# A change to a kernel

A Trainium2 kernel in Tile for eight cores. Each change is traced through the code before it is run; then its result is given, and at the end why.

## The inputs

From the reference program:

~~~python
D_MODEL = 1024
BATCH = 1
SEQ = 512
DEPTH = 1
DEC_BATCH = 1
DEC_SEQ = 1024
PAST_LEN = 128
N_FOURIER_GROUPS = 4
FOURIER_GROUP_DIM = 128
FOURIER_WIDTH = N_FOURIER_GROUPS * FOURIER_GROUP_DIM
N_RET_HEADS = 8
RET_QK_DIM = 64
RET_V_DIM = 128
RET_QK_WIDTH = N_RET_HEADS * RET_QK_DIM
RET_V_WIDTH = N_RET_HEADS * RET_V_DIM
CHUNK = 128
ROPE_THETA = 10000.0
D_FF = 2816
CONV_WIDTH = 3
NORM_EPS = 1e-6
GN_EPS = 1e-5
IN_SPLITS = [FOURIER_WIDTH, RET_QK_WIDTH, RET_QK_WIDTH, RET_V_WIDTH, RET_V_WIDTH, D_MODEL, D_MODEL]
IN_WIDTH = sum(IN_SPLITS)
kernel_name = "hybrid_fnet_retention_convglu_encoder"
_drawn_inputs = setup_float32
def setup_float32(seed: int = 0) -> dict:
    key = jax.random.key(0)
    ks = jax.random.split(key, 16)
    f32 = jnp.float32
    gamma0 = 1.0 - 2.0 ** (-5.0 - np.arange(N_RET_HEADS, dtype=np.float32))
    logit0 = jnp.asarray(np.log(gamma0 / (1.0 - gamma0)).astype(np.float32))
    decay_logit = logit0[None, None, :] + 0.05 * jax.random.normal(ks[7], (DEPTH, 2, N_RET_HEADS), f32)
    return {
        "x_prompt": jax.random.normal(ks[0], (BATCH, SEQ, D_MODEL), f32),
        "x_sample": jax.random.normal(ks[1], (DEC_BATCH, DEC_SEQ, D_MODEL), f32),
        "norm1_g": 1.0 + 0.02 * jax.random.normal(ks[2], (DEPTH, D_MODEL), f32),
        "w_in": jax.random.normal(ks[3], (DEPTH, D_MODEL, IN_WIDTH), f32) * D_MODEL ** -0.5,
        "w_four_proj": jax.random.normal(ks[4], (DEPTH, FOURIER_WIDTH, D_MODEL), f32) * FOURIER_WIDTH ** -0.5,
        "w_ret_proj": jax.random.normal(ks[5], (DEPTH, RET_V_WIDTH, D_MODEL), f32) * RET_V_WIDTH ** -0.5,
        "w_out": jax.random.normal(ks[6], (DEPTH, D_MODEL, D_MODEL), f32) * D_MODEL ** -0.5,
        "ret_decay_logit": decay_logit,
        "norm2_g": 1.0 + 0.02 * jax.random.normal(ks[8], (DEPTH, D_MODEL), f32),
        "w_up": jax.random.normal(ks[9], (DEPTH, D_MODEL, 2 * D_FF), f32) * D_MODEL ** -0.5,
        "conv_w": jax.random.normal(ks[10], (DEPTH, CONV_WIDTH, D_FF), f32) * CONV_WIDTH ** -0.5,
        "conv_b": 0.01 * jax.random.normal(ks[11], (DEPTH, D_FF), f32),
        "w_down": jax.random.normal(ks[12], (DEPTH, D_FF, D_MODEL), f32) * D_FF ** -0.5,
        "final_norm_g": 1.0 + 0.02 * jax.random.normal(ks[13], (D_MODEL,), f32),
    }
def setup_float32(seed=0):
    import zlib
    import numpy as np
    out = dict(_drawn_inputs(seed))
    spreads = {}
    factors = {'norm1_g': 3.409, 'norm2_g': 4.077, 'conv_b': 23.395, 'final_norm_g': 7.509}
    for name, (base, spread) in spreads.items():
        noise = np.random.default_rng([zlib.crc32(name.encode()), seed]).standard_normal(out[name].shape)
        drawn = base * np.exp(spread * noise) if base else spread * noise
        out[name] = __import__('jax').numpy.asarray(drawn.astype(out[name].dtype))
    for name, factor in factors.items():
        out[name] = (out[name] * factor).astype(out[name].dtype)
    return out
def setup_inputs():
    return {k: jnp.asarray(v).astype(jnp.bfloat16) for k, v in setup_float32(0).items()}
~~~

## The kernel

This version passes the check below. Lines that stand in the diff are not repeated here, as marked.

~~~python
import math
import ml_dtypes
import numpy as np
import concourse.bass as bass
import concourse.tile as tile
from concourse import mybir
from concourse.libnrt import (
    PhysicalAddress,
    get_dma_mask_from_physical,
    logical_to_physical_core_id,
)
BF = mybir.dt.bfloat16
F32 = mybir.dt.float32
I32 = mybir.dt.int32
AF = mybir.ActivationFunctionType
OP = mybir.AluOpType
AX = mybir.AxisListType
NCOL = 1542
PB = 2
SB = 516
def input_shard_spec():
    return {"ret_decay_logit": (None, None, ("core_a", "core_b", "hbm"))}
def _tables():
    t = {}
# ... lines 25 to 33 stand in the diff
        tab = np.stack([np.cos(a), -np.sin(a)], 0).reshape(2, k, 128, n)
        return tab.transpose(2, 0, 1, 3).astype(ml_dtypes.bfloat16)
    t["fs"] = seq(512)
    t["fp"] = seq(256)
    p1 = 2 * np.pi * np.arange(512) / 1024
    p2 = 2 * np.pi * np.arange(256) / 512
    tw = np.concatenate(
        [np.cos(p1).reshape(4, 128), np.cos(p2).reshape(2, 128), np.sin(p1).reshape(4, 128), np.sin(p2).reshape(2, 128)], 0
    )
    t["tw"] = tw.T.astype(np.float32)
    a = 2 * np.pi * ((np.arange(128)[:, None] * np.arange(128)[None, :]) % 128) / 128
    cc, ss = np.cos(a) / math.sqrt(128), np.sin(a) / math.sqrt(128)
    t["ch"] = np.concatenate(
        [cc[:, :64], ss[:, :64], cc[:, 64:], ss[:, 64:]], 1
    ).astype(ml_dtypes.bfloat16)
    j = np.arange(128)[:, None].astype(np.float64)
    i = np.arange(128)[None, :].astype(np.float64)
    eq = np.where(j < 64, i + 1, 128 - i)
    pos = np.concatenate([eq, np.maximum(i - j, 0), np.maximum(j - i, 0), 127 - j, j, t.pop("tw")], 1)
    t["pos"] = pos.astype(np.float32)
    t["pair"] = (np.equal.outer(np.arange(128) % 64, np.arange(128) % 64) / 1024).astype(np.float32)
    t["id"] = np.eye(128).astype(ml_dtypes.bfloat16)
    return t
def _a2a_masks(src_phys, dst_phys):
    taken = 0
    out = {}
    order = sorted(range(8), key=lambda r: bin(get_dma_mask_from_physical(src_phys, dst_phys[r])).count("1"))
    for r in order:
        free = get_dma_mask_from_physical(src_phys, dst_phys[r]) & ~taken
        es = [e for e in range(16) if free >> e & 1][:2]
        assert len(es) == 2
        m = sum(1 << e for e in es)
        taken |= m
        out[r] = m
    return out
def kernel(tc: tile.TileContext, ins: dict, outs: list) -> None:
    nc = tc.nc
    tabs = {k: nc.inline_tensor(v, name="tab_" + k) for k, v in _tables().items()}
    x_p, x_s = ins["x_prompt"], ins["x_sample"]
    w_in = ins["w_in"]
    pid = nc.partition_id()
    with (
        tc.sbuf_pool(name="big", bufs=1) as big,
        tc.psum_pool(name="ps", bufs=1) as ps,
    ):
        A1, A2, BB, CC = 0, 49408, 49408 + 90112, 49408 + 90112 + 49152
        cnt = [0]
        def at(off, shape, dt, name):
            return big.tile(shape, dt, name=name, offset=off)
        class Bump:
            def __init__(self, off, end):
                self.off, self.end = off, end
            def __call__(self, shape, dt, name):
                n = int(np.prod(shape[1:])) * mybir.dt.size(dt)
                n = (n + 31) // 32 * 32
                t = at(self.off, shape, dt, name)
                self.off += n
                assert self.off <= self.end, (name, self.off, self.end)
                return t
        def mm(shape=(128, 512)):
            cnt[0] += 1
            return ps.tile(list(shape), F32, name=f"mm{cnt[0]}", tag="mm", bufs=5)
        def tr():
            cnt[0] += 1
            return ps.tile([128, 8, 128], BF, name=f"tr{cnt[0]}", tag="tr", bufs=3)
        c = Bump(CC, CC + 24128)
        ident = c([128, 128], BF, "ident")
        ones = c([128, 128], BF, "ones")
        vecs = c([128, 128], F32, "vecs")
        xo = c([128, 8, 196], BF, "xo")
        uo = c([128, 8, 196], BF, "uo")
        sgr = c([128, 8, 196], BF, "sgr")
        ta = c([128, 8, 196], BF, "ta")
# ... lines 107 to 115 stand in the diff
        a = Bump(A2, A2 + 90112)
        o_raw = a.off
        wf = a([128, 8, 128], BF, "wf")
        wqk = a([128, 8, 128], BF, "wqk")
        wv = a([128, 8, 128], BF, "wv")
        qq = at(o_raw, [128, 12, 128], BF, "qq")
        zk = at(o_raw + 3072, [128, 12, 128], BF, "zk")
        o_t = a.off
        wfT = a([128, 8, 128], BF, "wfT")
# ... lines 125 to 143 stand in the diff
        proj = a([128, 12, 384], BF, "proj")
        qkT = a([128, 3, 8, 128], BF, "qkT")
        qfbT = a([128, 12, 128], BF, "qfbT")
        sT = a([128, 12, 128], BF, "sT")
        S = a([128, 12, 128], F32, "S")
        Sb = a([128, 12, 128], BF, "Sb")
        o_osq = a.off
        osq = [a([128, 4, 128], BF, f"osq{i}") for i in range(2)]
        sqs = at(o_osq, [128, 1024], BF, "sqs")
        rtok = [a([128, 4, 128], BF, f"rtok{i}") for i in range(2)]
        ybuf = a([64, NCOL], BF, "ybuf")
        rbuf = a([128, NCOL], BF, "rbuf")
        wg = [at(BB + 8192 * i, [128, 8, 512], BF, f"wg{i}") for i in range(6)]
        wfour = at(A1 + 24672, [128, 4, 1024], BF, "wfour")
        wret = at(A1 + 24672 + 8192, [128, 8, 1024], BF, "wret")
        wout = at(A1, [128, 8, 1024], BF, "wout")
        sc = nc.scalar
        sy = nc.sync
# ... lines 162 to 168 stand in the diff
            gp.memset(rbuf[:, lo:hi], 0.0)
# ... lines 170 to 175 stand in the diff
        sc.dma_start(out=wf[:], in_=w_k[:, :, bass.ds((pid // 2) * 128, 128)])
        sc.dma_start(out=wqk[:, :, 0:64], in_=w_k[:, :, bass.ds(pid * 64 + 512, 64)])
        sc.dma_start(out=wqk[:, :, 64:128], in_=w_k[:, :, bass.ds(pid * 64 + 1024, 64)])
        sc.dma_start(out=wv[:], in_=w_k[:, :, bass.ds(pid * 128 + 1536, 128)])
        sy.dma_start(out=ident[:], in_=tabs["id"][:, :])
        for i in range(3):
            sy.dma_start(out=xt[i][:], in_=x_s[0, 128 * i : 128 * (i + 1), :])
        sy.dma_start(out=chn[:], in_=tabs["ch"][:, bass.ds((pid % 2) * 128, 128)])
        for i in range(3, 5):
            sy.dma_start(out=xt[i][:], in_=x_s[0, 128 * i : 128 * (i + 1), :])
        sy.dma_start(out=pos[:], in_=tabs["pos"][:, :])
        for i in range(5, 8):
            sy.dma_start(out=xt[i][:], in_=x_s[0, 128 * i : 128 * (i + 1), :])
        sy.dma_start(out=rope[:], in_=tabs["rope"][:, :, :])
        for i in range(4):
            sy.dma_start(out=xt[8 + i][:], in_=x_p[0, 128 * i : 128 * (i + 1), :])
        sy.dma_start(out=wg[0][:], in_=w_k[:, :, 2560:3072])
        sy.dma_start(out=fsT[:], in_=tabs["fs"][:, :, :, :])
        sy.dma_start(out=wg[1][:], in_=w_k[:, :, 3072:3584])
        sy.dma_start(out=fpT[:], in_=tabs["fp"][:, :, :, :])
        sy.dma_start(out=vrows[8:16, :], in_=ins["norm2_g"][0].rearrange("(k p) -> k p", p=128))
        sy.dma_start(out=vrows[16:82, :], in_=ins["conv_w"][0].flatten().rearrange("(k p) -> k p", p=128))
# ... lines 198 to 206 stand in the diff
            y0 = ti.bitcast(F32)
            src = y0
            for _ in range(2):
                ve.tensor_tensor(out=t, in0=src, in1=src, op=OP.mult)
                ve.scalar_tensor_tensor(out=t, in0=t, scalar=-0.5, in1=v, op0=OP.mult, op1=OP.mult)
                ve.scalar_tensor_tensor(out=y, in0=t, scalar=1.5, in1=src, op0=OP.add, op1=OP.mult)
                src = y
        g1 = vecs[:, 104:112]
        g2 = vecs[:, 8:16]
        lgx = small[:, 0:2]
        lab = small[:, 2:4]
        lg = small[:, 4:6]
        lgq = small[:, 6:7]
        kd = small[:, 7:9]
        g128 = small[:, 9:10]
        ve.tensor_copy(out=lgx, in_=lgb[:])
        ve.tensor_scalar(out=lab, in0=lgx, scalar1=-1.0, scalar2=None, op0=OP.mult)
        ve.tensor_tensor(out=lab, in0=lab, in1=lgx, op=OP.min)
        sc.activation(out=lab, in_=lab, func=AF.Exp)
        sc.activation(out=lab, in_=lab, func=AF.Ln, bias=1.0)
        ve.scalar_tensor_tensor(out=lg, in0=lgx, scalar=0.0, in1=lab, op0=OP.min, op1=OP.subtract)
        ve.tensor_copy(out=lgq[0:64], in_=lg[0:64, 0:1])
        ve.tensor_copy(out=lgq[64:128], in_=lg[64:128, 1:2])
        sc.activation(out=g128, in_=lgq, func=AF.Exp, scale=128.0)
        def decay():
            sc.activation(out=qdec[:], in_=pos[:, 0:128], func=AF.Exp, scale=lgq)
            ve.tensor_scalar(out=dtm[:], in0=pos[:, 128:256], scalar1=lg[:, 0:1], scalar2=None, op0=OP.mult)
            ve.scalar_tensor_tensor(
                out=dtm[:], in0=pos[:, 256:384], scalar=lg[:, 1:2], in1=dtm[:], op0=OP.mult, op1=OP.add
            )
            sc.activation(out=dmat[:], in_=dtm[:], func=AF.Exp)
# ... lines 238 to 243 stand in the diff
            ve.tensor_copy(out=g1, in_=vp[:, 0, 0:8])
            wp = tr()
            for k in range(8):
                pe.transpose(wp[:, k, :], wf[:, k, :], ident[:])
            ve.tensor_copy(out=wfT[:], in_=wp[:])
            for half in range(2):
                wm = mm()
                for k in range(4):
                    pe.matmul(
                        wm[:, 128 * k : 128 * (k + 1)], lhsT=wfT[:, 4 * half + k, :], rhs=chn[:], start=True, stop=True
                    )
                ve.tensor_tensor(
                    out=wall[:, 4 * half : 4 * half + 4, 0:128],
                    in0=wm[:].rearrange("p (k n) -> p k n", k=4),
# ... lines 258 to 281 stand in the diff
            for k in range(8):
                pe.transpose(p[:, k, :], xt[t][:, 128 * k : 128 * (k + 1)], ident[:])
            sc.activation(out=sqs[:], in_=xt[t][:], func=AF.Square, accum_out=ssq[:, t : t + 1])
            ve.tensor_copy(out=xT[:, :, coff[t] : coff[t] + 128], in_=p[:])
        def rst(lo, hi):
            ve.tensor_scalar(
                out=ssq[:, lo:hi], in0=ssq[:, lo:hi], scalar1=1.0 / 1024, scalar2=1e-6, op0=OP.mult, op1=OP.add
            )
            q0, q1 = next(scr), next(scr)
            newton(rstd[:, lo:hi], ssq[:, lo:hi], small[:, q0 : q0 + 4], small[:, q1 : q1 + 4].bitcast(I32))
        def project(t):
            p = mm()
            for k in range(8):
                pe.matmul(
                    p[:, 0:384], lhsT=xT[:, k, coff[t] : coff[t] + 128], rhs=wall[:, k, :], start=k == 0, stop=k == 7
                )
            sc.activation(out=proj[:, t, :], in_=p[:, 0:384], func=AF.Copy, scale=rstd[:, t : t + 1])
        rcnt = [0]
# ... lines 300 to 320 stand in the diff
            for i in range(4):
                pe.transpose(p[:, i, :], qq[:, t0 + i, :], ident[:])
            for i in range(4):
                pe.transpose(p[:, 4 + i, :], zk[:, t0 + i, :], ident[:])
            g = t0 // 4
            sc.activation(out=qkT[:, g, :, :], in_=p[:], func=AF.Copy)
            ve.tensor_tensor(
                out=qfbT[:, t0 : t0 + 4, :], in0=qkT[:, g, 0:4, :],
                in1=qdec[:].unsqueeze(1).to_broadcast([128, 4, 128]), op=OP.mult,
            )
            s = mm()
            for i in range(4):
                pe.matmul(s[:, 128 * i : 128 * (i + 1)], lhsT=qkT[:, g, 4 + i, :], rhs=qkT[:, g, i, :], start=True, stop=True)
            ve.tensor_tensor(
                out=sT[:, t0 : t0 + 4, :], in0=s[:].rearrange("p (t n) -> p t n", t=4),
                in1=dmat[:].unsqueeze(1).to_broadcast([128, 4, 128]), op=OP.mult,
            )
        def ret_states(t0, n):
            kvs = []
# ... lines 340 to 360 stand in the diff
            ocnt[0] += 1
            o = mm()
            for i in range(4):
                t = t0 + i
                sl = o[:, 128 * i : 128 * (i + 1)]
# ... lines 366 to 375 stand in the diff
            p = tr()
            for i in range(4):
                pe.transpose(p[:, i, :], rtok[u][:, i, :], ident[:])
            sc.activation(
                out=rbuf[:, coff[t0] : coff[t0] + 512], in_=p[:, 0:4, :].rearrange("p t n -> p (t n)"), func=AF.Copy, scale=0.5
            )
        def fourier(t0, n, tab, l0, s0):
            h = n // 2
            f0 = proj[:, t0 : t0 + h, 0:128]
            f1 = proj[:, t0 + h : t0 + n, 0:128]
            lc, ls = lhsC[:, l0 : l0 + h, :], lhsS[:, l0 : l0 + h, :]
            ve.tensor_tensor(out=lc[:, :, 0:64], in0=f0[:, :, 0:64], in1=f1[:, :, 0:64], op=OP.add)
            ve.tensor_tensor(out=ls[:, :, 0:64], in0=f0[:, :, 64:128], in1=f1[:, :, 64:128], op=OP.add)
            o, m1, m2 = (ftm[:, i, 0:h, :] for i in range(3))
            gp.tensor_tensor(out=o, in0=f0, in1=f1, op=OP.subtract)
            ve.tensor_tensor(out=m1, in0=o, in1=tw[:, l0 : l0 + h].unsqueeze(2).to_broadcast([128, h, 128]), op=OP.mult)
            ve.tensor_tensor(out=m2, in0=o, in1=tw[:, 6 + l0 : 6 + l0 + h].unsqueeze(2).to_broadcast([128, h, 128]), op=OP.mult)
            ve.tensor_tensor(out=lc[:, :, 64:128], in0=m1[:, :, 0:64], in1=m2[:, :, 64:128], op=OP.subtract)
            ve.tensor_tensor(out=ls[:, :, 64:128], in0=m2[:, :, 0:64], in1=m1[:, :, 64:128], op=OP.add)
            p = mm()
            N = 64 * n
            for k in range(h):
                pe.matmul(p[:, 0:N], lhsT=lc[:, k, :], rhs=tab[:, 0, k, :], start=k == 0, stop=False)
                pe.matmul(p[:, 0:N], lhsT=ls[:, k, :], rhs=tab[:, 1, k, :], start=False, stop=k == h - 1)
# ... lines 400 to 420 stand in the diff
        for t in range(2, 4):
            xpose(t)
        rst(0, 4)
        gp.memset(zk[:, :, 0:64], 0.0)
        for t in range(4, 8):
            xpose(t)
            project(t - 4)
        rst(4, 8)
        decay()
        ropes(0, 0)
        for t in range(8, 12):
# ... lines 432 to 440 stand in the diff
        ret_scores(4)
        ret_states(0, 8)
        ropes(8, 0)
        fourier(0, 8, fsT, 0, SB)
# ... lines 445 to 451 stand in the diff
        ret_out(8)
        with tc.collective(replica_groups=[list(range(8))], shared_outs=[yrecv[:], rrecv[:]], sems=1) as cc:
            for arm in tc.SwitchCoreId([mybir.EngineType.Pool], n=256):
                h = arm.logical % 8
                base = arm.logical - h
                phys = [logical_to_physical_core_id(base + r, node_id_4=arm.node_id_4, trn_type="TRN2") for r in range(8)]
                masks = _a2a_masks(arm.pa.phys, phys)
                trs = []
                for r in range(8):
                    pa = PhysicalAddress.from_phys(phys[r])
                    def dst(ap):
                        return bass.Dst(ap, rid=pa.rid, pnc=pa.pnc, write_sem=cc.sems[0].sem)
                    hp = 64 * (h % 2)
                    ps0, ss0 = PB - 1 + 64 * r, SB - 1 + 128 * r
                    trs.append(
                        bass.RemoteDMATransfer(
                            dma_engine_mask=masks[r],
                            pieces=[
                                ([ybuf[:, ps0 : ps0 + 66]], [dst(yrecv[hp : hp + 64, h // 2, 0:66])]),
                                ([ybuf[:, ss0 : ss0 + 130]], [dst(yrecv[hp : hp + 64, h // 2, 66:196])]),
                                ([rbuf[:, ps0 : ps0 + 66]], [dst(rrecv[:, h, 0:66])]),
                                ([rbuf[:, ss0 : ss0 + 130]], [dst(rrecv[:, h, 66:196])]),
                            ],
                            alu_op=bass.HOSTGEN_ALU_COPY,
# ... lines 476 to 482 stand in the diff
                mt = m + e
                for k in range(8):
                    pe.matmul(
                        p[:, 196 * e : 196 * (e + 1)], lhsT=wg[mt // 4][:, k, 128 * (mt % 4) : 128 * (mt % 4 + 1)],
                        rhs=uo[:, k, :], start=k == 0, stop=k == 7,
                    )
            dst_t = (sgr, ta, tb)[m // 8]
            j = m % 8
            p3 = p[:, 0:392].rearrange("p (e n) -> p e n", e=2)
            sc.activation(out=dst_t[:, j : j + 2, :], in_=p3, func=AF.Tanh, scale=0.5)
            if m < 8:
                ve.scalar_tensor_tensor(
                    out=sgr[:, j : j + 2, :], in0=sgr[:, j : j + 2, :], scalar=1.0, in1=p3, op0=OP.add, op1=OP.mult
# ... lines 496 to 501 stand in the diff
        for k in range(0, 8, 4):
            ve.tensor_tensor(out=rrecv[:, k : k + 4, :], in0=rrecv[:, k : k + 4, :], in1=sgr[:, k : k + 4, :], op=OP.mult)
        for m in range(8):
            p = mm()
            for k in range(4):
                pe.matmul(p[:, 0:196], lhsT=wfour[:, k, 128 * m : 128 * (m + 1)], rhs=yrecv[:, k, :], start=k == 0, stop=k == 3)
            for k in range(8):
                pe.matmul(p[:, 196:392], lhsT=wret[:, k, 128 * m : 128 * (m + 1)], rhs=rrecv[:, k, :], start=k == 0, stop=k == 7)
            ve.scalar_tensor_tensor(out=ta[:, m, :], in0=ta[:, m, :], scalar=1.0, in1=p[:, 0:196], op0=OP.add, op1=OP.mult)
            ve.scalar_tensor_tensor(out=tb[:, m, :], in0=tb[:, m, :], scalar=1.0, in1=p[:, 196:392], op0=OP.add, op1=OP.mult)
            ve.tensor_tensor(out=ta[:, m, :], in0=ta[:, m, :], in1=tb[:, m, :], op=OP.add)
        x2 = xo
        for m in range(8):
            p = mm()
            for k in range(8):
                pe.matmul(p[:, 0:196], lhsT=wout[:, k, 128 * m : 128 * (m + 1)], rhs=ta[:, k, :], start=k == 0, stop=k == 7)
            ve.scalar_tensor_tensor(out=x2[:, m, :], in0=p[:, 0:196], scalar=0.5, in1=xo[:, m, :], op0=OP.mult, op1=OP.add)
            sc.activation(out=uo[:, m, :], in_=x2[:, m, :], func=AF.Copy, scale=g2[:, m : m + 1])
            sc.activation(out=tb[:, m, :], in_=x2[:, m, :], func=AF.Square)
        wu = []
        wu_k = ins["w_up"][0].rearrange("(k p) n -> p k n", p=128)
# ... lines 523 to 530 stand in the diff
        for i in range(11):
            d = at(A1 + 4096 * i, [128, 2, 1024], BF, f"wd{i}")
            wd.append(d)
        for i in (6, 7, 8, 9, 10, 0, 1, 2, 3, 4, 5):
            sy.dma_start(out=wd[i][:], in_=wd_k[:, 2 * i : 2 * i + 2, :])
        fg = ins["final_norm_g"].rearrange("(h n) -> h n", h=2)
        for h in range(2):
            sy.dma_start(out=fing[64 * h : 64 * h + 64, :], in_=fg[h : h + 1, :].to_broadcast([64, 512]))
        sy.dma_start(out=pair[:], in_=tabs["pair"][:, :])
        outb = [b([128, 512], BF, f"outb{i}") for i in range(3)]
        fsq = b([128, 512], BF, "fsq")
        hgs = [b([128, 196], BF, f"hg{i}") for i in range(3)]
# ... lines 543 to 552 stand in the diff
            p = mm()
            for k in range(8):
                pe.matmul(p[:, 0:196], lhsT=g[:, k, cs], rhs=uo[:, k, :], start=k == 0, stop=k == 7)
            for k in range(8):
                pe.matmul(p[:, 196:392], lhsT=v[:, k, cs], rhs=uo[:, k, :], start=k == 0, stop=k == 7)
            return p
        def up_post(i, p):
            hg, hc, ge = hgs[i % 3], hcs[i % 3], ges[i % 3]
            def cw(j):
                return vecs[:, 16 + 22 * j + i : 17 + 22 * j + i]
            ve.tensor_tensor(out=hg[:], in0=p[:, 0:196], in1=r2, op=OP.mult)
            sc.activation(out=hc[:], in_=hg[:, 1:195], func=AF.Identity, scale=cw(1), bias=vecs[:, 82 + i : 83 + i])
            ve.scalar_tensor_tensor(out=hc[:], in0=hg[:, 0:194], scalar=cw(0), in1=hc[:], op0=OP.mult, op1=OP.add)
            ve.scalar_tensor_tensor(out=hc[:], in0=hg[:, 2:196], scalar=cw(2), in1=hc[:], op0=OP.mult, op1=OP.add)
            sc.activation(out=ge[:], in_=hc[:], func=AF.Gelu)
# ... lines 568 to 585 stand in the diff
                        p[64 * hf : 64 * hf + 64, 128 * m : 128 * (m + 1)], lhsT=x2[:, 4 * hf + m, h0 + 1 : h0 + 65],
                        rhs=ident[:], start=m == 0, stop=False,
                    )
            for i in range(22):
                for hf in range(2):
                    pe.matmul(
# ... lines 592 to 597 stand in the diff
            pe.matmul(q[:, 0:1], lhsT=pair[:], rhs=f[0], start=True, stop=True)
            ve.tensor_scalar(out=f[1], in0=q[:, 0:1], scalar1=1e-6, scalar2=None, op0=OP.add)
            newton(f[2], f[1], f[3], f[4].bitcast(I32))
            ve.scalar_tensor_tensor(out=ob[:], in0=p[:], scalar=f[2], in1=fing[:], op0=OP.mult, op1=OP.mult)
            rv = recv[bi]
            with tc.collective(
                replica_groups=[list(range(8))], shared_outs=[rv[:]], sems=1, alternate_barrier_sems=True
            ) as cc:
                for arm in tc.SwitchCoreId([mybir.EngineType.Pool], n=256):
                    r = arm.logical % 8
                    base = arm.logical - r
                    phys = [
                        logical_to_physical_core_id(base + q, node_id_4=arm.node_id_4, trn_type="TRN2") for q in range(8)
                    ]
                    pa = PhysicalAddress.from_phys(phys[0])
                    d = bass.Dst(rv[:, r, :], rid=pa.rid, pnc=pa.pnc, write_sem=cc.sems[0].sem)
                    cc.remote_dma_fused(
                        [
                            bass.RemoteDMATransfer(
                                dma_engine_mask=get_dma_mask_from_physical(arm.pa.phys, phys[0]),
                                srcs=[ob[:]], dsts=[d], alu_op=bass.HOSTGEN_ALU_COPY,
                            )
                        ]
# ... lines 621 to 633 stand in the diff
~~~

## The check

Each version is built for the chip and then run in the instruction-level simulator with its race detector on. The run must end, and the outputs must be finite and agree with the reference within bounds. A version can fail by a data race, a semaphore race, a deadlock, NaN or inf, wrong values, a read of memory that it has not written, or a refusal by the build. The simulator fills memory that was never written with NaN and refuses most reads of bytes that still belong to an earlier tile. Tile gives a tile its slot at its first write; tiles of one tag take their slots in the order in which the code first writes them, while other ready work may be reordered; a deadlock over slots is found when the kernel is built.

## Change 1, to the kernel above

~~~diff
--- before.py
+++ after.py
@@ -25,9 +25,8 @@
     inv = 10000.0 ** (-np.arange(0, 64, 2, dtype=np.float64) / 64)
     ang = np.arange(1024)[:, None] * inv[None, :]
     c, s = np.cos(ang), np.sin(ang)
-    cq, sq = c / 8, s / 8
-    rope = np.concatenate([cq, cq, c, c, -sq, sq, -s, s], axis=1)
-    t["rope"] = rope.reshape(8, 128, 256).transpose(1, 0, 2).astype(ml_dtypes.bfloat16)
+    rope = np.concatenate([c, -s, s], axis=1)
+    t["rope"] = rope.reshape(8, 128, 96).transpose(1, 0, 2).astype(ml_dtypes.bfloat16)
     def seq(n):
         a = 2 * np.pi * ((np.arange(n)[:, None] * np.arange(n)[None, :]) % n) / n
         k = n // 128
@@ -107,9 +106,10 @@
         tb = c([128, 8, 196], BF, "tb")
         yrecv = c([128, 4, 196], BF, "yrecv")
         rrecv = c([128, 8, 196], BF, "rrecv")
-        fing = c([128, 512], BF, "fing")
-        small = c([128, 128], F32, "small")
-        pair = c([128, 128], F32, "pair")
+        small = c([128, 144], F32, "small")
+        identf = c([128, 128], F32, "identf")
+        onesf = c([128, 128], F32, "onesf")
+        dg = c([128, 196], F32, "dg")
         lgb = c([128, 2], BF, "lgb")
         xT = at(A1, [128, 8, NCOL], BF, "xT")
         xt = [at(A1 + 24672 + 2048 * i, [128, 1024], BF, f"xt{i}") for i in range(12)]
@@ -125,19 +125,19 @@
         vrows = a([128, 128], BF, "vrows")
         vrows1 = a([128, 128], BF, "vrows1")
         chn = a([128, 128], BF, "chn")
-        kfb = a([128, 12, 128], BF, "kfb")
+        kf0 = a([128, 12, 128], BF, "kf0")
+        kb0 = a([128, 12, 128], BF, "kb0")
         wall = a([128, 8, 384], BF, "wall")
         fsT = a([128, 2, 4, 512], BF, "fsT")
         fpT = a([128, 2, 2, 256], BF, "fpT")
         lhsC = a([128, 6, 128], BF, "lhsC")
         lhsS = a([128, 6, 128], BF, "lhsS")
         ftm = a([128, 3, 4, 128], BF, "ftm")
-        rope = a([128, 8, 256], BF, "rope")
+        rope = a([128, 8, 96], BF, "rope")
         rtmp = [a([128, 4, 128], BF, f"rtmp{i}") for i in range(4)]
         pos = a([128, 398], F32, "pos")
         tw = pos[:, 386:398]
-        own_r = a([128, 3, 196], F32, "own_r")
-        own_i = a([128, 196], F32, "own_i")
+        rob = a([128, 196], BF, "rob")
         dtm = a([128, 128], F32, "dtm")
         qdec = a([128, 128], BF, "qdec")
         dmat = a([128, 128], BF, "dmat")
@@ -162,7 +162,10 @@
         ve = nc.vector
         gp = nc.gpsimd
         pe = nc.tensor
-        gp.memset(S[:], 0.0)
+        gp.memset(S[:, 0, :], 0.0)
+        gp.memset(S[:, 8, :], 0.0)
+        gp.memset(kf0[:, :, 64:128], 0.0)
+        gp.memset(kb0[:, :, 0:64], 0.0)
         for lo, hi in ((0, 2), (514, 516), (1540, 1542)):
             gp.memset(xT[:, :, lo:hi], 0.0)
             gp.memset(ybuf[:, lo:hi], 0.0)
@@ -170,6 +173,8 @@
         w_k = w_in[0].rearrange("(k p) n -> p k n", p=128)
         ve.memset(vrows1[:], 0.0)
         ve.memset(ones[:], 1.0)
+        gp.memset(onesf[:], 1.0)
+        ve.tensor_copy(out=identf[:], in_=ident[:])
         ve.memset(vrows[:], 0.0)
         sc.dma_start(out=vrows1[0:8, :], in_=ins["norm1_g"][0].rearrange("(k p) -> k p", p=128))
         sc.dma_start(out=lgb[:], in_=ins["ret_decay_logit"][0].rearrange("a b -> b a").to_broadcast([128, 2]))
@@ -198,9 +203,10 @@
         sy.dma_start(out=vrows[82:104, :], in_=ins["conv_b"][0].rearrange("(k p) -> k p", p=128))
         for i in range(2, 6):
             sy.dma_start(out=wg[i][:], in_=w_k[:, :, 2560 + 512 * i : 2560 + 512 * (i + 1)])
-        sy.dma_start(out=wfour[:], in_=ins["w_four_proj"][0].rearrange("(k p) n -> p k n", p=128))
-        sy.dma_start(out=wret[:], in_=ins["w_ret_proj"][0].rearrange("(k p) n -> p k n", p=128))
-        sy.dma_start(out=wout[:], in_=ins["w_out"][0].rearrange("(k p) n -> p k n", p=128))
+        for w, nm, n in ((wfour, "w_four_proj", 4), (wret, "w_ret_proj", 8), (wout, "w_out", 8)):
+            src = ins[nm][0].rearrange("(k p) n -> p k n", p=128)
+            for k in range(0, n, 2):
+                sy.dma_start(out=w[:, k : k + 2, :], in_=src[:, k : k + 2, :])
         ncount = [0]
         def newton(y, v, t, ti):
             ve.tensor_scalar(out=ti, in0=v.bitcast(I32), scalar1=-0.5, scalar2=float(0x5F3759DF), op0=OP.mult, op1=OP.add)
@@ -238,6 +244,7 @@
             sc.activation(out=kd[:, 0:1], in_=pos[:, 384:385], func=AF.Exp, scale=lg[:, 0:1])
             sc.activation(out=kd[:, 1:2], in_=pos[:, 385:386], func=AF.Exp, scale=lg[:, 1:2])
         vmean = small[:, 16:24]
+        g1s = vecs[:, 112:120]
         def wall_prep():
             vp = tr()
             pe.transpose(vp[:, 0, :], vrows1[:], ident[:])
@@ -258,24 +265,32 @@
                     in1=g1[:, 4 * half : 4 * half + 4].unsqueeze(2).to_broadcast([128, 4, 128]),
                     op=OP.mult,
                 )
-            for k in range(8):
-                ve.tensor_scalar(
-                    out=wall[:, k, 128:256], in0=wqk[:, k, :], scalar1=g1[:, k : k + 1], scalar2=None, op0=OP.mult
+            for a, f in ((0, 0.125), (64, 1.0)):
+                gp.tensor_scalar(out=g1s, in0=g1, scalar1=f, scalar2=None, op0=OP.mult)
+                gp.tensor_tensor(
+                    out=wall[:, :, 128 + a : 192 + a], in0=wqk[:, :, a : a + 64],
+                    in1=g1s.unsqueeze(2).to_broadcast([128, 8, 64]), op=OP.mult,
                 )
             ve.tensor_reduce(out=vmean, in_=wv[:], axis=AX.X, op=OP.add)
-            ve.tensor_scalar(out=vmean, in0=vmean, scalar1=1.0 / 128, scalar2=None, op0=OP.mult)
-            for k in range(8):
-                ve.tensor_scalar(
-                    out=wall[:, k, 256:384], in0=wv[:, k, :], scalar1=vmean[:, k : k + 1], scalar2=g1[:, k : k + 1],
-                    op0=OP.subtract, op1=OP.mult,
-                )
+            ve.scalar_tensor_tensor(out=vmean, in0=vmean, scalar=-1.0 / 128, in1=g1, op0=OP.mult, op1=OP.mult)
+            for k in range(8):
+                if k % 2:
+                    sc.activation(
+                        out=wall[:, k, 256:384], in_=wv[:, k, :], func=AF.Identity, scale=g1[:, k : k + 1],
+                        bias=vmean[:, k : k + 1],
+                    )
+                else:
+                    ve.tensor_scalar(
+                        out=wall[:, k, 256:384], in0=wv[:, k, :], scalar1=g1[:, k : k + 1], scalar2=vmean[:, k : k + 1],
+                        op0=OP.mult, op1=OP.add,
+                    )
         def vecs_prep():
             vp = tr()
             pe.transpose(vp[:, 0, :], vrows[:], ident[:])
             ve.tensor_copy(out=vecs[:, 0:104], in_=vp[:, 0, 0:104])
         ssq = small[:, 24:36]
         rstd = small[:, 36:48]
-        scr = iter(range(56, 128, 4))
+        scr = iter(range(48, 120, 4))
         coff = [SB + 128 * i for i in range(8)] + [PB + 128 * i for i in range(4)]
         def xpose(t):
             p = tr()
@@ -300,21 +315,25 @@
         def ropes(t0, c0):
             a_, b_ = rtmp[2 * (rcnt[0] % 2)], rtmp[2 * (rcnt[0] % 2) + 1]
             rcnt[0] += 1
-            src = proj[:, t0 : t0 + 4, 128:256]
-            ve.tensor_tensor(out=a_[:], in0=src, in1=rope[:, c0 : c0 + 4, 0:128], op=OP.mult)
-            s5 = proj[:, t0 : t0 + 4, 128:256].rearrange("p t (a h d) -> p t a h d", a=2, h=2)
-            r5 = rope[:, c0 : c0 + 4, 128:256].rearrange("p t (a h d) -> p t a h d", a=2, h=2)
-            b5 = b_[:].rearrange("p t (a h d) -> p t a h d", a=2, h=2)
+            src = proj[:, t0 : t0 + 4, 128:256].rearrange("p t (b d) -> p t b d", b=4)
+            ve.tensor_tensor(
+                out=a_[:].rearrange("p t (b d) -> p t b d", b=4), in0=src,
+                in1=rope[:, c0 : c0 + 4, 0:32].unsqueeze(2).to_broadcast([128, 4, 4, 32]), op=OP.mult,
+            )
+            b4 = b_[:].rearrange("p t (b d) -> p t b d", b=4)
             for h in range(2):
-                ve.tensor_tensor(out=b5[:, :, :, h, :], in0=s5[:, :, :, 1 - h, :], in1=r5[:, :, :, h, :], op=OP.mult)
+                ve.tensor_tensor(
+                    out=b4[:, :, h::2, :], in0=src[:, :, 1 - h :: 2, :],
+                    in1=rope[:, c0 : c0 + 4, 32 + 32 * h : 64 + 32 * h].unsqueeze(2).to_broadcast([128, 4, 2, 32]), op=OP.mult,
+                )
             ve.tensor_tensor(out=qq[:, t0 : t0 + 4, 0:64], in0=a_[:, :, 0:64], in1=b_[:, :, 0:64], op=OP.add)
             ve.tensor_tensor(out=qq[:, t0 : t0 + 4, 64:128], in0=a_[:, :, 0:64], in1=b_[:, :, 0:64], op=OP.add)
             ve.tensor_tensor(out=zk[:, t0 : t0 + 4, 64:128], in0=a_[:, :, 64:128], in1=b_[:, :, 64:128], op=OP.add)
             gp.tensor_scalar(
-                out=kfb[:, t0 : t0 + 4, 0:64], in0=zk[:, t0 : t0 + 4, 64:128], scalar1=kd[:, 0:1], scalar2=None, op0=OP.mult
+                out=kf0[:, t0 : t0 + 4, 0:64], in0=zk[:, t0 : t0 + 4, 64:128], scalar1=kd[:, 0:1], scalar2=None, op0=OP.mult
             )
             gp.tensor_scalar(
-                out=kfb[:, t0 : t0 + 4, 64:128], in0=zk[:, t0 : t0 + 4, 64:128], scalar1=kd[:, 1:2], scalar2=None, op0=OP.mult
+                out=kb0[:, t0 : t0 + 4, 64:128], in0=zk[:, t0 : t0 + 4, 64:128], scalar1=kd[:, 1:2], scalar2=None, op0=OP.mult
             )
         def ret_scores(t0):
             p = tr()
@@ -340,21 +359,20 @@
             for g in range(n // 4):
                 p = mm()
                 for i in range(4):
-                    t = t0 + 4 * g + i
-                    pe.matmul(p[:, 128 * i : 128 * (i + 1)], lhsT=kfb[:, t, :], rhs=proj[:, t, 256:384], start=True, stop=True)
+                    t, u = t0 + 4 * g + i, t0 + n - 1 - (4 * g + i)
+                    if 4 * g + i == n - 1:
+                        break
+                    sl = p[:, 128 * i : 128 * (i + 1)]
+                    pe.matmul(sl, lhsT=kf0[:, t, :], rhs=proj[:, t, 256:384], start=True, stop=False)
+                    pe.matmul(sl, lhsT=kb0[:, u, :], rhs=proj[:, u, 256:384], start=False, stop=True)
                 kvs.append(p)
-            def kv(i, lo):
-                return kvs[i // 4][lo : lo + 64, 128 * (i % 4) : 128 * (i % 4 + 1)]
             for i in range(n - 1):
                 ve.scalar_tensor_tensor(
-                    out=S[0:64, t0 + i + 1, :], in0=S[0:64, t0 + i, :], scalar=g128[0:64], in1=kv(i, 0), op0=OP.mult, op1=OP.add
+                    out=S[:, t0 + i + 1, :], in0=S[:, t0 + i, :], scalar=g128,
+                    in1=kvs[i // 4][:, 128 * (i % 4) : 128 * (i % 4 + 1)], op0=OP.mult, op1=OP.add,
                 )
-                b = n - 1 - i
-                ve.scalar_tensor_tensor(
-                    out=S[64:128, t0 + b - 1, :], in0=S[64:128, t0 + b, :], scalar=g128[64:128], in1=kv(b, 64),
-                    op0=OP.mult, op1=OP.add,
-                )
-            sc.activation(out=Sb[:, t0 : t0 + n, :], in_=S[:, t0 : t0 + n, :], func=AF.Copy)
+            sc.activation(out=Sb[0:64, t0 : t0 + n, :], in_=S[0:64, t0 : t0 + n, :], func=AF.Copy)
+            sc.activation(out=Sb[64:128, t0 : t0 + n, :], in_=S[64:128, t0 : t0 + n, :][:, ::-1, :], func=AF.Copy)
         ocnt = [0]
         def ret_out(t0):
             u = ocnt[0] % 2
@@ -366,10 +384,10 @@
                 pe.matmul(sl, lhsT=sT[:, t, :], rhs=proj[:, t, 256:384], start=True, stop=False)
                 pe.matmul(sl, lhsT=qfbT[:, t, :], rhs=Sb[:, t, :], start=False, stop=True)
             o3 = o[:].rearrange("p (t n) -> p t n", t=4)
-            sc.activation(out=osq[u][:], in_=o3, func=AF.Square)
             qs = [next(scr) for _ in range(4)]
             v, r, n0, n1 = (small[:, q : q + 4] for q in qs)
-            ve.tensor_reduce(out=v, in_=osq[u][:], axis=AX.X, op=OP.add)
+            for i in range(4):
+                sc.activation(out=osq[u][:, i, :], in_=o3[:, i, :], func=AF.Square, accum_out=v[:, i : i + 1])
             ve.tensor_scalar(out=v, in0=v, scalar1=1.0 / 128, scalar2=1e-5, op0=OP.mult, op1=OP.add)
             newton(r, v, n0, n1.bitcast(I32))
             ve.tensor_tensor(out=rtok[u][:], in0=o3, in1=r.unsqueeze(2).to_broadcast([128, 4, 128]), op=OP.mult)
@@ -400,21 +418,35 @@
             yv = ybuf[:, s0 : s0 + 2 * N].rearrange("p (m two) -> p m two", two=2)
             scale = 1.0 / math.sqrt(2 * N)
             sc.activation(out=yv[:, :, 0], in_=p[0:64, 0:N], func=AF.Copy, scale=scale)
-            ve.tensor_scalar(out=yv[:, :, 1], in0=p[64:128, 0:N], scalar1=scale, scalar2=None, op0=OP.mult)
+            sc.activation(out=yv[:, :, 1], in_=p[64:128, 0:N], func=AF.Copy, scale=scale)
         xosq = tb
-        def rsq_cols(v_ps):
-            v, t, y = own_r[:, 0, :], own_r[:, 1, :], own_r[:, 2, :]
-            ve.tensor_scalar(out=v, in0=v_ps, scalar1=1.0 / 1024, scalar2=1e-6, op0=OP.mult, op1=OP.add)
-            newton(y, v, t, own_i[:].bitcast(I32))
-            return y
+        def tok_rstd(sq, y, v, n0, n1):
+            q = mm()
+            for e, (lo, hi) in enumerate(((0, 128), (128, 196))):
+                for k in range(8):
+                    pe.matmul(q[0 : hi - lo, e : e + 1], lhsT=sq[:, k, lo:hi], rhs=ones[:, 0:1], start=k == 0, stop=k == 7)
+            ve.tensor_scalar(out=v[:, 0:1], in0=q[:, 0:1], scalar1=1.0 / 1024, scalar2=1e-6, op0=OP.mult, op1=OP.add)
+            ve.tensor_scalar(out=v[0:68, 1:2], in0=q[0:68, 1:2], scalar1=1.0 / 1024, scalar2=1e-6, op0=OP.mult, op1=OP.add)
+            newton(y, v, n0, n1.bitcast(I32))
+        def bcast(y, diag):
+            ve.tensor_scalar(out=diag[:, 0:128], in0=identf[:], scalar1=y[:, 0:1], scalar2=None, op0=OP.mult)
+            ve.tensor_scalar(out=diag[0:68, 128:196], in0=identf[0:68, 0:68], scalar1=y[0:68, 1:2], scalar2=None, op0=OP.mult)
+            q = mm()
+            pe.matmul(q[:, 0:128], lhsT=onesf[:], rhs=diag[:, 0:128], start=True, stop=True)
+            pe.matmul(q[:, 128:196], lhsT=onesf[0:68, :], rhs=diag[0:68, 128:196], start=True, stop=True)
+            return q
+        def own_pre():
+            ve.tensor_copy(out=xo[:, :, 0:66], in_=xT[:, :, bass.ds(pid * 64 + PB - 1, 66)])
+            ve.tensor_copy(out=xo[:, :, 66:196], in_=xT[:, :, bass.ds(pid * 128 + SB - 1, 130)])
+            gp.tensor_tensor(out=xosq[:], in0=xo[:], in1=xo[:], op=OP.mult)
+            gp.tensor_tensor(out=uo[:], in0=xo[:], in1=g1.unsqueeze(2).to_broadcast([128, 8, 196]), op=OP.mult)
         def own_uo():
-            gp.tensor_tensor(out=xosq[:], in0=xo[:], in1=xo[:], op=OP.mult)
-            vo = mm()
-            for k in range(8):
-                pe.matmul(vo[:, 0:196], lhsT=ones[:], rhs=xosq[:, k, :], start=k == 0, stop=k == 7)
-            ro = rsq_cols(vo[:, 0:196])
-            gp.tensor_tensor(out=uo[:], in0=xo[:], in1=g1.unsqueeze(2).to_broadcast([128, 8, 196]), op=OP.mult)
-            gp.tensor_tensor(out=uo[:], in0=uo[:], in1=ro.unsqueeze(1).to_broadcast([128, 8, 196]), op=OP.mult)
+            y, v, n0, n1 = (small[:, 120 + 2 * i : 122 + 2 * i] for i in range(4))
+            ve.memset(v, 1.0)
+            tok_rstd(xosq, y, v, n0, n1)
+            q = bcast(y, dg)
+            sc.activation(out=rob[:], in_=q[:, 0:196], func=AF.Copy)
+            gp.tensor_tensor(out=uo[:], in0=uo[:], in1=rob[:].unsqueeze(1).to_broadcast([128, 8, 196]), op=OP.mult)
         for t in range(2):
             xpose(t)
         wall_prep()
@@ -432,9 +464,9 @@
             xpose(t)
             project(t - 4)
         rst(8, 12)
-        ve.tensor_copy(out=xo[:, :, 0:66], in_=xT[:, :, bass.ds(pid * 64 + PB - 1, 66)])
-        ve.tensor_copy(out=xo[:, :, 66:196], in_=xT[:, :, bass.ds(pid * 128 + SB - 1, 130)])
+        own_pre()
         ret_scores(0)
+        own_uo()
         ropes(4, 4)
         for t in range(8, 12):
             project(t)
@@ -445,7 +477,6 @@
         ret_scores(8)
         ret_states(8, 4)
         vecs_prep()
-        own_uo()
         ret_out(0)
         ret_out(4)
         fourier(8, 4, fpT, 4, PB)
@@ -476,7 +507,7 @@
                         )
                     )
                 cc.remote_dma_fused(trs)
-            cc.wait_inc(cc.sems[0], 16, acquire=[yrecv[:], rrecv[:]])
+            cc.wait_inc(cc.sems[0], 16, acquire=[yrecv[:], rrecv[:]], expected_ns=6000)
         for m in range(0, 24, 2):
             p = mm()
             for e in range(2):
@@ -496,6 +527,8 @@
                 )
         b = Bump(BB, BB + 49152)
         hT = b([128, 22, 194], BF, "hT")
+        fing = b([128, 512], BF, "fing")
+        pair = b([128, 128], F32, "pair")
         recv = [b([128, 8, 512], BF, f"recv{i}") for i in range(3)]
         for i in range(3):
             gp.memset(recv[i][:], 0.0)
@@ -523,8 +556,10 @@
         for i in range(11):
             g = at(A2 + 8192 * i, [128, 8, 256], BF, f"wug{i}")
             v = at(A2 + 8192 * i + 4096, [128, 8, 256], BF, f"wuv{i}")
-            sy.dma_start(out=g[:], in_=wu_k[:, :, 256 * i : 256 * (i + 1)])
-            sy.dma_start(out=v[:], in_=wu_k[:, :, 2816 + 256 * i : 2816 + 256 * (i + 1)])
+            for k in (0, 4):
+                sy.dma_start(out=g[:, k : k + 4, :], in_=wu_k[:, k : k + 4, 256 * i : 256 * (i + 1)])
+            for k in (0, 4):
+                sy.dma_start(out=v[:, k : k + 4, :], in_=wu_k[:, k : k + 4, 2816 + 256 * i : 2816 + 256 * (i + 1)])
             wu.append((g, v))
         wd = []
         wd_k = ins["w_down"][0].rearrange("(k p) n -> p k n", p=128)
@@ -543,10 +578,9 @@
         hcs = [b([128, 194], BF, f"hc{i}") for i in range(3)]
         ges = [b([128, 194], BF, f"ge{i}") for i in range(3)]
         fsm = b([128, 32], F32, "fsm")
-        r2s = b([128, 3, 196], F32, "r2s")
-        r2i = b([128, 196], F32, "r2i")
+        r2s = b([128, 196], F32, "r2s")
         r2b = b([128, 196], BF, "r2b")
-        r2 = r2s[:, 2, :]
+        r2 = r2s[:]
         def up_mm(i):
             g, v = wu[i // 2]
             cs = slice(128 * (i % 2), 128 * (i % 2) + 128)
@@ -568,18 +602,19 @@
             gp.tensor_tensor(out=ge[:], in0=ge[:], in1=r2b[:, 1:195], op=OP.mult)
             ve.tensor_tensor(out=hT[:, i, :], in0=ge[:], in1=p[:, 197:391], op=OP.mult)
         p0 = up_mm(0)
-        vn = mm()
-        for m in range(8):
-            pe.matmul(vn[:, 0:196], lhsT=ones[:], rhs=tb[:, m, :], start=m == 0, stop=m == 7)
-        ve.tensor_scalar(out=r2s[:, 0, :], in0=vn[:, 0:196], scalar1=1.0 / 1024, scalar2=1e-6, op0=OP.mult, op1=OP.add)
-        newton(r2, r2s[:, 0, :], r2s[:, 1, :], r2i[:].bitcast(I32))
+        f = [fsm[:, 24 + 2 * i : 26 + 2 * i] for i in range(4)]
+        ve.memset(f[1], 1.0)
+        tok_rstd(tb, f[0], f[1], f[2], f[3])
+        p1 = up_mm(1)
+        rq = bcast(f[0], dg)
+        ve.tensor_copy(out=r2, in_=rq[:, 0:196])
         ve.tensor_copy(out=r2b[:], in_=r2)
         up_post(0, p0)
-        for i in range(1, 22):
+        up_post(1, p1)
+        for i in range(2, 22):
             up_post(i, up_mm(i))
-        def down(bi, h0):
+        def down_mm(bi, h0):
             p = mm()
-            ob = outb[bi]
             for m in range(4):
                 for hf in range(2):
                     pe.matmul(
@@ -592,6 +627,9 @@
                         p[64 * hf : 64 * hf + 64, :], lhsT=hT[:, i, h0 : h0 + 64],
                         rhs=wd[i // 2][:, i % 2, 512 * hf : 512 * (hf + 1)], start=False, stop=i == 21,
                     )
+            return p
+        def down_post(bi, p):
+            ob = outb[bi]
             f = [fsm[:, 8 * bi + q : 8 * bi + q + 1] for q in range(6)]
             sc.activation(out=fsq[:], in_=p[:], func=AF.Square, accum_out=f[0])
             q = mm()
@@ -621,13 +659,16 @@
                     )
                     if r == 0:
                         tot = sum(bin(get_dma_mask_from_physical(q, phys[0])).count("1") for q in phys)
-                        cc.wait_inc(cc.sems[0], tot, acquire=[rv[:]])
+                        cc.wait_inc(cc.sems[0], tot, acquire=[rv[:]], expected_ns=4000)
             if bi == 0:
                 ov = outs[0][0].rearrange("(r t) (h c) -> h t r c", t=64, h=2)
             else:
                 ov = outs[1][0].rearrange("(r e t) (h c) -> e h t r c", t=64, e=2, h=2)[bi - 1]
             for h, eng in ((0, sy), (1, sc)):
                 eng.dma_start(out=ov[h], in_=rv[64 * h : 64 * h + 64, :, :])
-        down(0, 0)
-        down(1, 66)
-        down(2, 130)
+        pa0 = down_mm(0, 0)
+        pa1 = down_mm(1, 66)
+        down_post(0, pa0)
+        pa2 = down_mm(2, 130)
+        down_post(1, pa1)
+        down_post(2, pa2)
~~~

### Trace

1. Hunks in order.
   - The rope table shrinks to 96 columns `[c, -s, s]`.
   - Pool `c` loses `fing` and `pair`. It gains `identf`, `onesf` and `dg`, and `small` grows to 144 columns.
   - Pool `a`: `kfb` becomes `kf0` and `kb0`, rope is smaller, and `rob` replaces `own_r`/`own_i`.
   - Memsets: `S` columns 0 and 8 only, plus the zero halves of `kf0`/`kb0`.
   - Setup: `gp.memset(onesf[:], 1.0)` and `ve.tensor_copy(out=identf[:], in_=ident[:])`.
   - Weight loads are split by k.
   - Wall preparation folds 1/8 into q, and scratch `scr` moves.
   - Ropes, states, the squares in `ret_out` and the last copy in `fourier` are rewritten.
   - `rsq_cols` becomes `tok_rstd` plus `bcast`, and own work moves earlier.
   - `expected_ns` is added to three collective waits.
   - `b` gains `fing` and `pair`. `w_up` loads are split, the second norm is rewritten, and `down` is split in two.

2. Space in `c`. Through `rrecv`: 256+256+512+5·3136+1568+3136 = 21408. Then `small` 576, `identf` 512, `onesf` 512, `dg` 784 and `lgb` 32 give 23824, against 24128. It fits.

3. Space in `a`.
   - Weights 6144, `wfT` 2048, three 256 tiles: 8960.
   - `kf0` and `kb0` bring 15104; `wall` 21248; `fsT` 29440; `fpT` 31488; `lhsC`/`lhsS` 34560; `ftm` 37632.
   - `rope` 39168; `rtmp` 43264; `pos` 44864; `rob` 45280; `dtm`, `qdec`, `dmat` 46304.
   - `proj` 55520; `qkT` 61664; `qfbT` 64736; `sT` 67808; `S` 73952; `Sb` 77024; `osq`/`rtok` 81120; `ybuf`/`rbuf` 87328.
   - The limit is 90112, so the assertion holds.

4. `identf`. Who writes `ident` before this read? In the order of the new code: memsets of `S`, `kf0`, `kb0`; the loop over `xT`, `ybuf`, `rbuf`; `w_k = ...`; `ve.memset(vrows1[:], 0.0)`; `ve.memset(ones[:], 1.0)`; `gp.memset(onesf[:], 1.0)`; then `ve.tensor_copy(out=identf[:], in_=ident[:])`. Only afterwards come `ve.memset(vrows[:], 0.0)`, the loads on `sc`, and then `sy.dma_start(out=ident[:], in_=tabs["id"][:, :])`. Could a left-out line fill `ident` earlier? Old lines 162 to 168 and 170 to 175 are printed in full in the diff, and 107 to 115 and 125 to 143 are allocations. None writes `ident`. Dependencies follow the order in which the code issues accesses, so the copy gets no edge from the load; the load instead comes after the copy as a write after a read. All 128 by 128 elements are read before anything has written them. No schedule repairs this, since the ordering edge runs the wrong way. `ident` has no first write and thus no slot at that point, so the read is refused, or it returns never-written bytes.

5. What would follow if it ran on? `bcast` multiplies `identf[:]` by `y`, and `onesf` sums the result over partitions, so NaN would spread through `rob` into `uo`. That is a consequence of the same read, later than the read itself.

6. Wall. q columns get `g1s` = g1/8, k columns g1. The second pass over `g1s` overwrites it after the first read on the same engine; that order is tracked. `g1s` is `vecs[:, 112:120]`, clear of `vecs[:, 0:104]` and of g1 at 104:112. v columns: wv·g1 − mean·g1 equals the old (wv − mean)·g1. GpSimd touches SBUF only.

7. Ropes. Four blocks of 32 are q0, q1, k0, k1. With h=0, output blocks 0 and 2 take source 1 and 3 times −s; with h=1, blocks 1 and 3 take source 0 and 2 times s. This matches the old layout, and the 1/8 now lives in wall.

8. States, n=8. i=0: kf0[0] and kb0[7] accumulate in slice 0. i=3: tokens 3 and 4. i=6: tokens 6 and 1. i=7 breaks. `start=True` on each slice clears the bank's bits, yet every group of two closes before the next opens, so no partial sum is lost. The scan reads columns 0..6 and writes 1..7; columns 0 and 8 are zeroed. The backward half at token t is column 7−t, which `[:, ::-1, :]` restores. For t0=8, n=4, columns 8..11 work likewise.

9. Scratch. `range(48, 120, 4)` yields 18 slots. Three `rst` calls take 6 and three `ret_out` calls take 12, making 18. `own_uo` takes 120..127. No overlap.

10. `tok_rstd`. The second column fills 68 partitions; `ve.memset(v, 1.0)` covers rows 68..127, so `newton` reads defined values. In PSUM, group e=0 closes before e=1 starts. `bcast` fills `diag[0:68, 128:196]`, and its matmul reads only rows 0:68. Both matmul operands are fp32. Apart from `identf`, each input is written.

11. Tail. `b` adds 8544+1024+512+24576+3072+1024+3744+128+800+416 = 43840, below 49152. `fsm` columns 24..31 are clear of the 8·bi+q columns, whose top is 21. At most `pa0`, `pa1` and one `q` of tag `mm` are alive at once, or `p0`, `p1` and the norm tiles, against five slots. `down_mm(2)` is first written after `down_post(0)`'s `q`, whose reads depend on nothing later. No slot cycle.

12. Weighing. Steps 2, 3 and 6 to 11 found nothing that fails. Step 4 is certain on every schedule: the copy of `ident` stands ahead of its only load. It is also among the first instructions, ahead of any NaN in a result. The forecast is a read of memory never written, with NaN as the less likely label of the same fault.

Verdict before the run: it reads memory that it has not written, or goes out of bounds (chance of passing: 3 in 100).

### Result

The version read memory that it had not written, or went out of bounds.

~~~text
concourse.bass_interp.WorkerFailure: Worker process crashed during simulation: 1 (exit code 1), 2 (exit code 1), 3 (exit code 1), 4 (exit code 1), 5 (exit code 1), 6 (exit code 1), 7 (exit code 1), 8 (exit code 1)
Worker 1 raised RuntimeError: Attempt to read data for sbuf tensor ident_107 (id: 6) accessed memory that's uninitialized
(The other workers' errors are in this exception's `raised`, and on stderr.)
~~~

## Trying a fix

Step 4 already found this fault. The message's `ident_107` (id: 6) is `ident`, and the uninitialized bytes are what `ve.tensor_copy(out=identf[:], in_=ident[:])` reads ahead of the only load. The copy has to follow that load in the code, so that the tracked dependency makes it wait.

~~~diff
--- before.py
+++ after.py
@@ -175,5 +175,4 @@
         ve.memset(ones[:], 1.0)
         gp.memset(onesf[:], 1.0)
-        ve.tensor_copy(out=identf[:], in_=ident[:])
         ve.memset(vrows[:], 0.0)
         sc.dma_start(out=vrows1[0:8, :], in_=ins["norm1_g"][0].rearrange("(k p) -> k p", p=128))
@@ -184,4 +183,5 @@
         sc.dma_start(out=wv[:], in_=w_k[:, :, bass.ds(pid * 128 + 1536, 128)])
         sy.dma_start(out=ident[:], in_=tabs["id"][:, :])
+        ve.tensor_copy(out=identf[:], in_=ident[:])
         for i in range(3):
             sy.dma_start(out=xt[i][:], in_=x_s[0, 128 * i : 128 * (i + 1), :])
~~~

With the copy after the load, Tile gives it a read-after-write wait, and both calls of `bcast` come later in the code. No space total or count of PSUM tiles changes. The run stopped near its start, so the rewritten states, norms and tail have not been shown to work; recounting their slices, zeroed columns and scratch finds no second fault, but one could still be hidden there. Chance of passing: 80 in 100.

The patched version passed the check.

The pass confirms the cause: with the copy traced after the load, the copy waits for the DMA and `identf` gets the identity. The patch cures the fault by one move and keeps the whole change. The run also exercised the rewritten states, norms and tail in the simulator; the patched version was not run on a chip.

## Why change 1 failed

Tile builds dependencies from the access history, in the order in which the code issues accesses. A read traced ahead of the write that should feed it gets no edge from that write; instead the write waits for the read. Before the change, the reads of `ident` stood in transposes and matmuls far behind its load.

A chip would be harmed (not run). `identf` would receive whatever the bytes of `ident` held before the load, and `bcast` multiplies it by the norm factors for `rob` and `r2`, so the results would be wrong without an error unless those bytes happened to hold the identity already.

The trace in hindsight. The forecast was right, decided by step 4.

Step 1 is false in "three collective waits": the diff adds `expected_ns` at two `wait_inc` lines. The second stands in `down_post`, which is called three times, so four collectives are concerned; in each of those three the line is traced again in every arm with `r == 0`.

Step 2 is false in "`dg` 784" and "give 23824": `Bump` rounds 784 up to 800, so the total is 23840, still below 24128.

Step 4 is wrong to give "thus no slot at that point" as the reason why the read is refused: `ident` has its address from a fixed offset, and the program was built. The simulator stopped the read because nothing had written those bytes, not because a place was missing.

Step 11's "At most `pa0`, `pa1` and one `q`" holds in code order only. The matmuls of `down_mm(2)` may run while the `newton` chain of `down_post(0)` still keeps `pa0` in use, so `pa2` can be alive beside all three. The five slots hold these tiles too, and the step's finding of no slot cycle stands.

The other sums recount correctly: 87328, 43840 and 18 scratch slots. The patched version's pass settles in the simulator the doubts closed in steps 6 to 11.

To carry over. When a change adds or moves a read of a tile, such as a setup copy of a loaded constant, find in code order the write that should feed it. Outside a loop, Tile's own dependencies never order a read traced before the load after it.
